# A change to a kernel

A Trainium2 kernel in raw Bass. Each change is traced through the code before it is run; then its result is given, and at the end why.

## The inputs

From the reference program:

~~~python
D_MODEL = 1024
BATCH = 1
SEQ = 256
DEPTH = 2
N_EVEN = (DEPTH + 1) // 2
N_ODD = DEPTH // 2
POOL_WINDOWS = (2, 4, 8, 16)
POOL_GROUPS = 4
POOL_WIDTH = D_MODEL // 2
POOL_GDIM = POOL_WIDTH // POOL_GROUPS
SGU_GROUPS = 4
SGU_WIDTH = D_MODEL // 2
SGU_GDIM = SGU_WIDTH // SGU_GROUPS
SGU_CHUNK = 128
EVEN_IN = POOL_WIDTH + 2 * SGU_WIDTH
EVEN_MIX = POOL_WIDTH + SGU_WIDTH
NSA_HEADS = 8
NSA_KV_GROUPS = 2
NSA_HPG = NSA_HEADS // NSA_KV_GROUPS
NSA_HEAD_DIM = 64
NSA_WIDTH = NSA_HEADS * NSA_HEAD_DIM
NSA_KV_WIDTH = NSA_KV_GROUPS * NSA_HEAD_DIM
CMP_BLOCK = 32
CMP_STRIDE = 16
CMP_HIDDEN = 128
SEL_BLOCK = 64
SEL_TOPK = 16
WINDOW = 512
Q_BLOCK = 128
FORCE_SCORE = 1.0e4
ROPE_THETA = 500000.0
ROPE_DIM = NSA_HEAD_DIM // 4
RET_HEADS = 4
RET_HEAD_DIM = 128
RET_WIDTH = RET_HEADS * RET_HEAD_DIM
RET_CHUNK = 128
RET_THETA = 10000.0
ODD_IN = NSA_WIDTH + 6 * NSA_KV_WIDTH + 3 * NSA_HEADS + 4 * RET_WIDTH
ODD_MIX = NSA_WIDTH + RET_WIDTH
NEG_INF = -1.0e30
N_MOD = 9
def setup_inputs(seed=0):
    out = dict(first_inputs(seed))
    for name, value in second_inputs(seed + 1).items():
        if name != "x":
            out[name + "_2"] = value
    return out
def setup_inputs(seed=0):
    import zlib
    import numpy as np
    out = dict(_drawn_inputs(seed))
    spreads = {}
    factors = {'ev_sgu_ln_g': 2.706,
     'ev_sgu_ln_b': 6.956,
     'od_cmp_k_pos': 8.0,
     'norm_g_2': 4.208,
     'da_subln_2': 8.0,
     'ga_q_norm_2': 8.0,
     'ga_k_norm_2': 8.0}
    for name, (base, spread) in spreads.items():
        noise = np.random.default_rng([zlib.crc32(name.encode()), seed]).standard_normal(out[name].shape)
        drawn = base * np.exp(spread * noise) if base else spread * noise
        out[name] = __import__('jax').numpy.asarray(drawn.astype(out[name].dtype))
    for name, factor in factors.items():
        out[name] = (out[name] * factor).astype(out[name].dtype)
    return out
~~~

## The kernel

This version passes the check below. Parts that the changes do not touch are left out, as marked.

~~~python
from collections import namedtuple
from contextlib import ExitStack
from dataclasses import dataclass
from typing import Any
import numpy as np
import concourse.bass as bass
from concourse import mybir
P = 128
D = 1024
KD = D // P
T = 256
F = 2816
KF = F // P
BLK = KD * 2 * P
# ... lines 15 to 19 left out
CHUNKS = ((0, 8), (8, 16), (16, 22))
SHORT_FIRST = ((0, 6), (6, 14), (14, 22))
MAIN, _at = {}, 0
for _name, _n in [("ev_in", 6), ("ev_out", 4), ("gu0", GU), ("od_in", 14), ("od_out", 4), ("gu1", GU), ("gu2", GU),
                  ("da_in", 12), ("da_out", 4), ("gu3", GU), ("gu4", GU), ("ga_in", 6), ("ga_out", 4), ("gu5", GU)]:
    MAIN[_name] = _at
    _at += _n
VEC_COLS = {}
# ... lines 28 to 36 left out
class Between:
    def __init__(self):
        self.marks, self.later = {}, {}
    def at(self, step, job):
# ... lines 41 to 66 left out
def build(nc, A, out):
    fp32, f32r, i32 = mybir.dt.float32, mybir.dt.float32r, mybir.dt.int32
    ACT, ALU, AX = mybir.ActivationFunctionType, mybir.AluOpType, mybir.AxisListType.X
    MUL, ADD, SUB, MAX = ALU.mult, ALU.add, ALU.subtract, ALU.max
    with ExitStack() as ctx:
        def sb(name, shape, dt=fp32):
            return ctx.enter_context(nc.sbuf_tensor(name, shape, dt))
        HX, HC = sb("HX", [P, KD, T]), sb("HC", [P, KD, T])
        WHI = [sb(f"whi{s}", [P, BLK], f32r) for s in range(HIS)]
        with ExitStack() as g:
            RAW = [g.enter_context(nc.sbuf_tensor(f"raw{s}", [P, BLK], fp32)) for s in range(SLOTS)]
        WLO = [sb(f"wlo{s}", [P, BLK], f32r) for s in range(SLOTS)]
        with ExitStack() as g:
# ... lines 80 to 91 stand in the diff
        SQ2, SQC = sb("sqx", [P, 2 * T]), [sb("sqc", [P, T])[:, :]]
        SQX = [SQ2[:, s * T:(s + 1) * T] for s in range(2)]
        DIAGX = sb("diagx", [P, T])
        SUMX, SUMC = [sb(f"sumx{n}", [P, T]) for n in "yhg"], [sb(f"sumc{n}", [P, T]) for n in "yhg"]
        VEC = sb("VEC", [P, NVEC])
        MOD = sb("MOD", [P, 144, 2])
        GA = sb("GA", [P, 2 * 6 * KD * 2])
        SMALL = sb("SMALL", [P, 128])
# ... lines 100 to 102 left out
        BANK = [ctx.enter_context(nc.psum_tensor(f"bank{n}", [P, 512], fp32)) for n in range(8)]
# ... lines 104 to 109 left out
        for n in names:
            sems[n] = ctx.enter_context(nc.semaphore(n))
        block = ctx.enter_context(nc.Block())
        def vec(name, a=0, n=None):
            at, size = VEC_COLS[name]
# ... lines 115 to 133 left out
        X = Lane("x", 0, HX, HNX, YX, GX, TMPX, SQX, DIAGX[:, :], *(s[:, :] for s in SUMX), 0,
                 (BANK[2], BANK[3], BANK[0], BANK[1]), (BANK[0], BANK[1]), (BANK[3], BANK[4]), BANK[2], BANK[3], False, False)
        C = Lane("c", 1, HC, HNC, YC, GC, TMPC, SQC, TMPC[1][:, 0:T], *(s[:, :] for s in SUMC), 64,
                 None, (BANK[6], BANK[7]), (BANK[7], BANK[6]), BANK[7], BANK[6], True, True)
        plan, ordinal, mains = [], {}, []
        def bisect_right(numbers, n):
            a, b = 0, len(numbers)
            while a < b:
# ... lines 142 to 147 stand in the diff
            taken, split_at, opened, jobs, behind = [], [0, 0, 0], [None], {}, [0]
            free, passed, gains_known = {}, set(), {}
            def up(name, n=1):
                count[name] += n
                return Mark(sems[name], count[name])
            def now(name):
                return Mark(sems[name], count[name])
            def on(eng, *marks):
                if eng is None:
                    return False
                for m in marks:
                    if m is not None:
                        eng.wait_ge(*m)
                return True
            def done(n):
                return Mark(sems["block_done"], n + 1)
            def load_weights():
                for n, (array, index, size, _) in enumerate(plan):
                    if n >= SLOTS:
                        sp.wait_ge(sems["block_done"], n - SLOTS + 1)
                    src = A[array][index[0]][:, index[1]:index[1] + size] if isinstance(index, tuple) else A[array][index]
                    sp.dma_start(RAW[n % SLOTS][:, 0:size], src).then_inc(sems[f"w_in{n % SLOTS}"], 16)
            def splits(n, last=False, most=None, apart=False, reach=3):
                other_half()
                near = bisect_right(mains, n)
                while split_at[0] < len(mains) and mains[split_at[0]] <= n + (reach if split_at[0] <= near else 2) \
                        and (split_at[0] < HIS or mains[split_at[0] - HIS] <= n - 1) and (most is None or split_at[0] < most):
                    q, m = split_at[0], mains[split_at[0]]
                    if act:
                        act.wait_ge(sems[f"w_in{m % SLOTS}"], 16 * (m // SLOTS + 1))
                        if q >= HIS:
                            act.wait_ge(*done(mains[q - HIS]))
                        size = plan[m][2]
                        NS.activation(WHI[q % HIS][:, 0:size], RAW[m % SLOTS][:, 0:size], ACT.Copy).then_inc(sems["w_hi"], 1)
# ... lines 182 to 191 left out
            def other_half():
# ... lines 193 to 195 left out
                if dve:
                    size = plan[m][2]
                    half = size // 2
                    NV.tensor_tensor(WLO[m % SLOTS][:, half:size], RAW[m % SLOTS][:, half:size],
                                     WHI[q % HIS][:, half:size].bitcast(fp32), SUB).then_inc(sems["w_lo"], 1)
                split_at[2] = split_at[1]
            def take(tag, array, index, size=BLK, split=True):
                while opened[0] not in (None, tag):
                    step("c")
                n = len(taken)
                taken.append((array, index, size, split))
                return n
            def landed(n):
                if pe and plan[n][3]:
# ... lines 210 to 230 stand in the diff
                        splits(n, last, apart=True)
                    if m == 0 and tiles == 2:
                        opened[0] = S.tag
                        yield ("d",)
                    opened[0] = None
                other_half()
                if mm is not None:
                    mm.then_inc(sems["block_done"], 1)
# ... lines 239 to 248 left out
            def settle(S):
                last = jobs.pop(S.tag, None)
                if last:
                    last()
            def halves(bank):
                return bank[:, 0:T], bank[:, T:2 * T]
            def first_blocks(S, n, dst, hi, lo):
                LAG = 5
                landed(n)
                for j in range(KD + LAG):
                    for m in range(2):
                        if j < KD and on(pe, None if m else hi[j]):
                            for w in range(2):
                                product(dst[0][:, m * T:(m + 1) * T], n, m * P, j, S.HN, 0, j, w, j == 0 and m == 0 and w == 0, False, True)
                    for m in range(2):
                        if 1 <= j <= KD and on(pe, None if m else lo[j - 1]):
                            mm = product(dst[0][:, m * T:(m + 1) * T], n, m * P, j - 1, S.HN, 1, j - 1, 0, False, j == KD, True)
                            if j == KD and m == 1:
                                mm.then_inc(sems["block_done"], 1)
                    if j == LAG:
                        splits(n)
                        landed(n + 1)
                    for m in range(2):
                        for w, xp in ((0, 0), (1, 0), (0, 1)) if j >= LAG and pe else ():
                            k = j - LAG
                            mm = product(dst[1][:, m * T:(m + 1) * T], n + 1, m * P, k, S.HN, xp, k, w, k == 0 and m == 0 and (w, xp) == (0, 0),
                                         k == KD - 1 and xp == 1, True)
                        if j == KD + LAG - 1 and m == 1 and pe:
                            mm.then_inc(sems["block_done"], 1)
                splits(n + 1)
            ALL = [(k, k) for k in range(KD)]
            def put_out(S, src, k, gain, *ready):
                t, first = S.tag, k == 0
                sq, gg, ev = up(f"{t}_sq"), up(f"{t}_gg"), up(f"{t}_evac")
                if on(act, *ready, *((*free.get((t, "sums"), ()), *free.get((t, "gain"), ())) if first else ())):
                    if not first and k > len(S.SQ):
                        act.wait_ge(sems[f"{t}_sq_sum"], count[f"{t}_sq_sum"] + 1 - len(S.SQ))
                    NS.activation(S.YY if first else S.SQ[k % len(S.SQ)], src, ACT.Square).then_inc(sq.sem, 1)
                    if k > 1:
                        act.wait_ge(sems[f"{t}_gg_sum"], count[f"{t}_gg_sum"])
                    NS.activation(S.GG if first else S.DIAG, src, ACT.Square, scale=gain(k)).then_inc(gg.sem, 1)
                    NS.activation(S.Y[:, k, :], src, ACT.Copy, scale=gain(k)).then_inc(ev.sem, 1)
                part = S.TMP[1][:, T:2 * T] if S.lag else S.TMP[0][:, 0:T]
                if first:
                    hs = up(f"{t}_hg_sum")
                    if on(dve, ev, *free.get((t, "sums"), ())):
                        NV.tensor_tensor(S.HG, S.H[:, k, :], S.Y[:, k, :], MUL).then_inc(hs.sem, 1)
                else:
                    hs0, gs0, ss0 = now(f"{t}_hg_sum"), now(f"{t}_gg_sum"), now(f"{t}_sq_sum")
                    ss, hg, gs, hs = up(f"{t}_sq_sum"), up(f"{t}_hg"), up(f"{t}_gg_sum"), up(f"{t}_hg_sum")
                    if on(dve, sq, ss0 if k > 1 else None):
                        NV.tensor_tensor(S.YY, S.YY, S.SQ[k % len(S.SQ)], ADD).then_inc(ss.sem, 1)
                    if on(dve, gg, gs0 if k > 1 else None):
                        NV.tensor_tensor(S.GG, S.GG, S.DIAG, ADD).then_inc(gs.sem, 1)
                    if on(dve, ev, hs0):
                        NV.tensor_tensor(part, S.H[:, k, :], S.Y[:, k, :], MUL).then_inc(hg.sem, 1)
                        dve.wait_ge(*hg)
                        NV.tensor_tensor(S.HG, S.HG, part, ADD).then_inc(hs.sem, 1)
                return ev
            def linear(S, name, blocks, dst, ready=(), first=None, gain=None, waits=None):
                marks, base, n_out = [], MAIN[name], 0
# ... lines 310 to 316 left out
                for j, (b, at, *alone) in enumerate(blocks):
                    tiles = 1 if alone else 2
                    if first is None or j >= 2:
                        yield ("D",)
                        n = take(S.tag, "w_main", base + b)
                        banks = (S.pair[j % 2], S.pair[j % 2])
                        dsts = halves(banks[0])
                        if gain is not None and not S.lag:
                            banks = S.tiles[2 * (j % 2)], S.tiles[2 * (j % 2) + 1]
                            dsts = banks[0][:, 0:T], banks[1][:, 0:T]
                        on(pe, *ready, *(free.get(x.name) for x in banks))
                        tile = up(f"{S.tag}_tile") if gain is not None else None
                        yield from two_tiles(S, n, dsts, S.HN, ALL, True, True, None if j else waits, tile, tiles, gain is not None and j == len(blocks) - 1)
                        at_n = n
                    else:
                        banks, at_n, tile = (S.pair[j],) * 2, n + j, None
                    def job(banks=banks, at_n=at_n, at=at, tile=tile, tiles=tiles):
                        if gain is not None:
                            for m in range(2):
                                src = banks[m][:, 0:T] if not S.lag else halves(banks[m])[m]
                                free[banks[m].name] = put_out(S, src, at + m, gain, done(at_n) if m or S.lag else tile)
                            marks.append(free[banks[1].name])
                            return
                        ev = up(f"{S.tag}_evac")
                        if on(act, done(at_n), *free.get((S.tag, "dst"), ())):
                            NS.activation(dst[:, at:at + tiles, :].rearrange("p a b -> p (a b)"), banks[0][:, 0:tiles * T], ACT.Copy).then_inc(ev.sem, 1)
                        free[banks[0].name] = ev
                        marks.append(ev)
# ... lines 345 to 353 stand in the diff
                    while lows:
                        lows.pop(0)()
                for c, pairs in enumerate(chunks):
                    for p in pairs:
                        gate, up_ = S.pair
                        if p == 0 and not S.chunked:
                            yield ("F",)
                            n = take(t, "w_main", base)
# ... lines 362 to 371 left out
                        def silu(p=p, ng=ng):
                            flush()
                            th, read = up(f"{t}_tanh"), up(f"{t}_gate_read")
                            if on(act, done(ng), held.get(p % 2)):
                                NS.activation(S.TMP[p % 2][:, :], gate[:, :], ACT.Tanh, scale=0.5).then_inc(th.sem, 1)
                            if on(dve, th):
                                NV.scalar_tensor_tensor(S.TMP[p % 2][:, :], S.TMP[p % 2][:, :], 1.0, gate[:, :], ADD, MUL).then_inc(read.sem, 1)
                            free[gate.name] = held["read", p % 2] = read
                        after(S, silu)
                        if nu is None:
                            yield ("D",)
# ... lines 383 to 389 stand in the diff
                                NV.scalar_tensor_tensor(S.TMP[p % 2][:, :], S.TMP[p % 2][:, :], 0.5, up_[:, :], MUL, MUL).then_inc(ud.sem, 1)
                            free[up_.name] = ud
                            g = [x[:, kt:kt + 2, :].rearrange("p a b -> p (a b)") for x in S.G]
                            if on(act, ud, down_done):
                                NS.activation(g[0], S.TMP[p % 2][:, :], ACT.Copy).then_inc(hi.sem, 1)
                            def low():
                                if on(dve, hi):
                                    NV.tensor_tensor(g[1], S.TMP[p % 2][:, :], g[0].bitcast(fp32), SUB).then_inc(lo.sem, 1)
                            lows.append(low)
                            held[p % 2] = lo
                            lo_marks[kt // 2] = lo
# ... lines 401 to 405 left out
                    if not S.chunked:
                        for mp in range(4):
                            banks = S.tiles[2 * (mp % 2)], S.tiles[2 * (mp % 2) + 1]
                            for cc, (k0, k1) in enumerate(SHORT_FIRST):
                                yield ("D",)
                                n = take(t, "w_down", (4 * which + mp, k0 * 2 * P), (k1 - k0) * 2 * P)
                                if cc == 0:
                                    on(pe, *(free.get(b.name) for b in banks))
                                ks = [(k - k0, k) for k in range(k0, k1)]
                                waits = {k: [lo_marks[k // 2]] for k in range(k0, k1) if k % 2 == 0} if mp == 0 else None
                                tile = up(f"{t}_tile") if cc == 2 else None
                                yield from two_tiles(S, n, [b[:, 0:T] for b in banks], S.G, ks, cc == 0, cc == 2, waits, tile, 2, mp == 3 and cc == 2)
# ... lines 418 to 424 stand in the diff
                        n = take(t, "w_down", (4 * which + mp, k0 * 2 * P), (k1 - k0) * 2 * P)
                        on(pe, free.get(bank.name))
                        ks = [(k - k0, k - k0) for k in range(k0, k1)]
                        waits = {k: [lo_marks[k // 2]] for k in range(0, k1 - k0, 2)} if mp == 0 else None
                        yield from two_tiles(S, n, halves(bank), S.G, ks, True, True, waits)
                        down_done = done(n)
                        def partial(mp=mp, n=n, bank=bank, c=c):
                            y = S.Y[:, 2 * mp:2 * mp + 2, :].rearrange("p a b -> p (a b)")
                            if c == 0:
                                free[bank.name] = ev = up("act_step")
                                if on(act, done(n), *free.get((t, "dst"), ())):
# ... lines 436 to 451 stand in the diff
                    NS.activation(dst, sums, ACT.Sqrt, bias=vec("eps6"), scale=1.0 / D).then_inc(root.sem, 1)
                if on(dve, root):
                    NV.reciprocal(dst, dst).then_inc(inv.sem, 1)
                return inv
            def table_of(func):
                if act:
                    NS.activation(SMALL[:, 126:127], vec("eps6"), func)
            def totals_of(dst, at, buf, n, start=True, stop=True):
# ... lines 460 to 474 left out
            def add_up(S, buf, bank, at, *ready):
                total = up(f"{S.tag}_total")
                if on(pe, *ready, free.get(bank.name)):
                    totals_of(bank, at, buf, T // 4).then_inc(total.sem, 1)
                return total
            N4 = T // 4
            def square_sum(S, loads):
# ... lines 482 to 484 left out
                for j in range(2):
# ... lines 486 to 488 left out
                    if on(dve, sq):
                        NV.tensor_reduce(part[j], halves_[j].rearrange("p k t -> p t k"), AX, ADD).then_inc(summed.sem, 1)
                    sums.append(summed)
                    yield ("L", 2.0 if t == "x" else 4.5)
                tot, kept = up(f"{t}_total"), up("dve_step")
# ... lines 494 to 497 left out
                if on(dve, tot):
                    NV.tensor_copy((HHC if S.lag else HHX)[:, 0:N4], bank[:, 0:N4]).then_inc(kept.sem, 1)
                free[bank.name] = kept
                return kept
            def norm(S, post, pre, ready, mod=(), opening=False, then=None):
# ... lines 503 to 506 left out
                if post:
# ... lines 508 to 523 left out
                    if pre:
                        a1, a2, a3, a4, a5 = (up("dve_step") for _ in range(5))
                        if on(dve, tot_h):
                            NV.tensor_tensor(rms_h, sum_h[:, 0:N4], rms, MUL).then_inc(a1.sem, 1)
                            dve.wait_ge(*a1)
                            NV.scalar_tensor_tensor(rms_h, sum_h[:, N4:2 * N4], 2.0, rms_h, MUL, ADD).then_inc(a2.sem, 1)
# ... lines 530 to 532 left out
                            NV.tensor_tensor(hh, hh, rms_h, ADD).then_inc(a4.sem, 1)
# ... lines 534 to 537 left out
                def scale(k):
                    sc = up(f"{t}_scaled")
                    if on(dve, rs_y if k == 0 else None, back[k - 2] if k >= 2 else None):
                        NV.tensor_tensor(S.TMP[k % 2][:, 0:T], S.Y[:, k, :], S.wide_y[:, 0:T], MUL).then_inc(sc.sem, 1)
# ... lines 542 to 560 left out
                first = scale(0) if ahead_of_root else None
# ... lines 562 to 577 left out
                gain, shift = pre
                his, los, sc = [], [], None
                for j in range(KD + 3):
# ... lines 581 to 591 left out
                    if 0 <= k < KD:
                        no, hi = up(f"{t}_normed"), up(f"{t}_hn_hi")
# ... lines 594 to 602 left out
                    if k >= 0:
                        lo = up(f"{t}_hn_lo")
# ... lines 605 to 620 left out
            def keep_split(S, src, k, cols, *ready):
                hi, lo = up(f"{S.tag}_hn_hi"), up(f"{S.tag}_hn_lo")
# ... lines 623 to 627 left out
            def turn(tiles, rot, cos, sin, bank, j, *ready):
                turned, part, straight, done_ = up("pe_step"), up("dve_step"), up("dve_step"), up("dve_step")
                n = tiles.shape[1]
                swapped, kept = (x[:, 0:n * T].rearrange("p (a b) -> p a b", a=n) for x in (bank, TMPX[j % 2]))
# ... lines 632 to 640 left out
            def swap_halves(tiles, half, j, *ready):
                swapped = up(f"swapped{j}", 16 * P // half)
                kept = TMPX[j][:, 0:2 * T].rearrange("p (a b) -> p a b", a=2)
# ... lines 644 to 649 left out
            def turn_halves(tiles, swapped, cos, sin, j):
                part, straight, done_ = up("dve_step"), up("dve_step"), up("dve_step")
                kept = TMPX[j][:, 0:2 * T].rearrange("p (a b) -> p a b", a=2)
# ... lines 653 to 659 left out
            def by_token(src, dst, banks, *ready):
                for g, j in enumerate(range(0, len(src), 4)):
                    bank, n = banks[g % len(banks)], min(4, len(src) - j)
                    turned, kept = up("pe_step"), up("act_step")
# ... lines 664 to 671 left out
            def tile_norm(S, pairs, gain, factor, ready, eps, sums, banks, keep=False, alike=True):
                n, last = len(pairs), {}
# ... lines 674 to 711 left out
                def scale_pair(j):
# ... lines 713 to 723 left out
                    if keep:
                        hi = up(f"{S.tag}_hn_hi")
# ... lines 726 to 728 left out
                def keep_low(j):
                    lo = up(f"{S.tag}_hn_lo")
# ... lines 731 to 746 left out
            def head_steps(S, tiles, gain, factor, square, diag_in, inv_at, totals, spread, kept_by, keep_at=None):
# ... lines 748 to 779 left out
                def normed():
# ... lines 781 to 788 left out
                    if keep_at is not None:
                        hi, lo = up(f"{S.tag}_hn_hi"), up(f"{S.tag}_hn_lo")
# ... lines 791 to 797 left out
            def attend(S, units, scale, PB, PT, neg_lam, ready, score_bank, turn_bank, out_bank, between, unit_ready=None, values=()):
                exps, mult, trans, copied, pv = {}, {}, {}, {}, {}
# ... lines 800 to 803 left out
                NEGM, MAXM, SUM, CO = 0, 6, 12, 18
# ... lines 805 to 884 left out
            def attend_context(units, scale, PB, PT, neg_lam, ready):
                S0, S1, base, n = BANK[6], BANK[7], C.col + 12, len(units)
                NEGM, MAXM, SUM, CO = (SMALL[:, base + 2 * j:base + 2 * j + 2] for j in range(4))
# ... lines 888 to 944 left out
            def post(S, L, j):
                return lambda k: column(GA, (L * 6 + 3 + j) * KD * 2 + S.seq, 2, k)
# ... lines 947 to 1064 left out
            def want(label):
                while label not in passed:
                    step("a" if ahead["c"] == "W" else "c")
                    if ahead["c"] == "W":
                        step("c")
# ... lines 1070 to 1073 left out
            def x_sequence():
# ... lines 1075 to 1272 left out
                def blocks_of(kv, *ready):
                    blk = up("dve_step", 2)
                    src = Z[:, 4 + kv, :]
# ... lines 1276 to 1344 left out
                turned, th = up("pe_step"), up("act_step")
# ... lines 1346 to 1373 left out
                probs, mult, trans, copied, pv, o_kept = {}, {}, {}, {}, {}, {}
# ... lines 1375 to 1397 left out
                for it in range(len(units) + 3):
# ... lines 1399 to 1464 left out
                    if v >= 0:
# ... lines 1466 to 1468 left out
                        if on(pe, copied[v], free.get(OB.name) if hf == 0 else None):
                            dst = OB[h64, 0:P]
# ... lines 1471 to 1492 left out
                for hh_ in range(2):
# ... lines 1494 to 1498 left out
                    if on(dve, tot):
                        NV.scalar_tensor_tensor(o2, bank[:, :], -1.0 / P, o2, MUL, ADD).then_inc(cen.sem, 1)
# ... lines 1501 to 1509 left out
                y = yield from linear(X, "od_out", OUT, None, waits=mixed, gain=gain1("mix_post", 1))
# ... lines 1511 to 1559 left out
                both = (slice(0, 64), slice(64, P))
# ... lines 1561 to 1567 left out
                between.at(4, lambda: turn_late(6))
                o = yield from attend(X, units, 0.125, PB, PT, LAM, kv_ready["kv0"],
                                      lambda u, a: (BANK[2 * (u % 2) + a], 0), BANK[4], BANK[5], between, lambda u: [roped[u // 4 * 2]], turned_v)
                paused.discard("a")
                passed.add("x_da")
                x = yield from tile_norm(X, [YX[:, h:h + 2, :] for h in range(0, 8, 2)], lambda h: vec("subln"), 1.0 - LAMBDA_INIT, [o], vec("eps6"), BANK[4], BANK[2:4], True)
                free["x", "gain"] = need(0, 5)
                y = yield from linear(X, "da_out", OUT, None, waits={2 * j: [x[1][j]] for j in range(4)}, gain=post(X, 0, 1))
# ... lines 1576 to 1586 stand in the diff
                VTX = piece(4, P)
                PB = [piece(2, 2 * T) for _ in range(3)]
                PT = [piece(2 * T) for _ in range(2)]
                CS = piece(2, T)
                in_tab = up("in_tab", 16)
                y = [now("x_evac")]
                if on(act, *y):
                    act.dma_start(CS, A["tab_ga"]).then_inc(in_tab.sem, 16)
# ... lines 1595 to 1599 left out
                tiles = [0, 4, 6, 8, 10]
                steps = [head_steps(X, Z[:, t:t + 2, :], vec("q_norm" if t else "k_norm"), None, YX[:, 6:8, :].rearrange("p a q -> p (a q)"), SQ2[:, :], 96 + 4 * i,
(BANK[3], 0), (BANK[2], 0), shared) for i, t in enumerate(tiles)]
# ... lines 1603 to 1605 left out
                    moved[i] = swap_halves(Z[:, tiles[i]:tiles[i] + 2, :], 64, i % 2, steps[i][3]["done"])
# ... lines 1607 to 1645 left out
                y = yield from linear(X, "ga_out", OUT, None, waits={h: [mixed[h]] for h in range(8)}, gain=post(X, 1, 1))
# ... lines 1647 to 1657 left out
            def c_sequence():
# ... lines 1659 to 1663 left out
                free["c", "gain"] = yield from await_rows(0, 2)
# ... lines 1665 to 1685 left out
                if on(dve, in_lam):
# ... lines 1687 to 1690 left out
                    NV.tensor_reduce(LP[:, 1:2], LM[:, 2, :], AX, ADD).then_inc(l3.sem, 1)
                if on(act, l3):
                    NS.activation(LP[:, 2:4], LP[:, 0:2], ACT.Exp).then_inc(le.sem, 1)
                if on(dve, le):
                    NV.tensor_tensor(LP[:, 4:5], LP[:, 3:4], LP[:, 2:3], SUB).then_inc(l4.sem, 1)
                    dve.wait_ge(*l4)
                    NV.tensor_scalar(LP[:, 5:6], LP[:, 4:5], -LAMBDA_INIT, None, ADD).then_inc(l5.sem, 1)
                kv_ready["kv0"] = [zk[-1], vt, l5]
                passed.add("kv0")
                piece = carve(ARC, 8 * T, 16 * T)
                PB, PT = piece(2, T), piece(T)
                units = [(Z[:, h, qt * P:(qt + 1) * P], KC[:, h, :], [VC[:, 8 * c + h, :] for c in range(2)], YC[:, h, qt * P:(qt + 1) * P])
                         for h in range(8) for qt in range(2)]
                o = yield from attend_context(units, 0.125, PB, PT, LAM, [vt, l5, zq[-1]])
                x = yield from tile_norm(C, [YC[:, h:h + 2, :] for h in range(0, 8, 2)], lambda h: vec("subln"), 1.0 - LAMBDA_INIT, [o], vec("eps6"), BANK[7], BANK[6:7], True)
                free["c", "gain"] = yield from await_rows(0, 5)
                y = yield from linear(C, "da_out", [(m, 2 * m) for m in range(4)], None, waits={2 * j: [x[1][j]] for j in range(4)}, gain=post(C, 0, 1))
# ... lines 1708 to 1718 stand in the diff
                    yield ("W",)
                piece = carve(ARC, 0, 16 * T)
                Z = piece(2, T)
                zv = yield from linear(C, "ga_in", [(1, 0)], Z, ready=x[1])
                zk = yield from linear(C, "ga_in", [(0, 0)], KC)
                vt = by_token([Z[:, g, c * P:(c + 1) * P] for c in range(2) for g in range(2)], VC[:, 0:4, :], (BANK[6],), zv[-1])
                kn = yield from tile_norm(C, [KC[:, 0:2, :]], lambda j: vec("k_norm"), None, [zk[-1]], vec("eps6"), BANK[7], BANK[6:7])
# ... lines 1726 to 1770 left out
def axial(rot_dim, heads):
    rows = T // 64
    row = np.repeat(np.arange(rows), 64).astype(np.float32)
    col = np.tile(np.arange(64), rows).astype(np.float32)
# ... lines 1775 to 1777 left out
    both = np.stack([np.cos(ang), np.sin(ang)]).astype(np.float32)
    both = np.concatenate([both, both], axis=2)
# ... lines 1780 to 1790 left out
def tables():
# ... lines 1792 to 1799 left out
    same = np.where(rel[:, None] >= 0, np.exp(np.maximum(rel, 0)[:, None] * log_gamma[:, None]), 0)
# ... lines 1801 to 1810 left out
def kernel(**inputs):
    import concourse.bacc as bacc
    from concourse.bass_utils import run_bass_kernel_spmd
    I = {k: np.asarray(v) for k, v in inputs.items()}
# ... lines 1815 to 1833 left out
    down = [down_blocks(a) for a in (I["ffn_w_down"][0], I["ffn_w_down"][1], *I["ffn_w_out_2"].reshape(4, F, D))]
# ... lines 1835 to 1841 left out
    parts = dict(
# ... lines 1843 to 1869 left out
    A = {}
    for name, a in arrays.items():
        A[name] = nc.dram_tensor(name, a.shape, mybir.dt.from_np(a.dtype), kind="ExternalInput").ap()
# ... lines 1873 to 1876 left out
~~~

## The check

Each version is built for the chip and then run in the instruction-level simulator with its race detector on. The run must end, and the outputs must be finite and agree with the reference within bounds. A version can fail by a data race, a semaphore race, a deadlock, NaN or inf, wrong values, a read of memory that it has not written, or a refusal by the build. The simulator fills memory that was never written with NaN and refuses most reads of bytes that still belong to an earlier tile.

## Change 1, to the kernel above

~~~diff
--- before.py
+++ after.py
@@ -80,12 +80,15 @@
             HNX = [g.enter_context(nc.sbuf_tensor(f"HNX_{n}", [P, KD, T], f32r)) for n in ("hi", "lo")]
             GX = [g.enter_context(nc.sbuf_tensor(f"GX_{n}", [P, KF, T], f32r)) for n in ("hi", "lo")]
         AX_HN, AX_G = 2 * KD * T, 2 * KF * T
-        ARX = sb("ARX", [P, AX_HN + AX_G + KD * T])
-        YX = ARX[:, AX_HN + AX_G:AX_HN + AX_G + KD * T].rearrange("p (a b) -> p a b", a=KD)
-        HNC = [sb(f"HNC_{n}", [P, KD, T], f32r) for n in ("hi", "lo")]
+        AX_ALL, AC_ALL = AX_HN + AX_G + KD * T, 16 * T + KD * T
         with ExitStack() as g:
-            GC = [g.enter_context(nc.sbuf_tensor(f"GC_{n}", [P, 8, T], f32r)) for n in ("hi", "lo")]
-        ARC = sb("ARC", [P, 16 * T + KD * T])
+            ARX = g.enter_context(nc.sbuf_tensor("ARX", [P, AX_ALL], fp32))
+            HNC = [g.enter_context(nc.sbuf_tensor(f"HNC_{n}", [P, KD, T], f32r)) for n in ("hi", "lo")]
+            with ExitStack() as g2:
+                GC = [g2.enter_context(nc.sbuf_tensor(f"GC_{n}", [P, 8, T], f32r)) for n in ("hi", "lo")]
+            ARC = g.enter_context(nc.sbuf_tensor("ARC", [P, AC_ALL], fp32))
+        BOTH = sb("BOTH", [P, AX_ALL + AX_HN + AC_ALL])
+        YX = ARX[:, AX_HN + AX_G:AX_ALL].rearrange("p (a b) -> p a b", a=KD)
         YC = ARC[:, 16 * T:].rearrange("p (a b) -> p a b", a=KD)
         KC, VC = sb("KC", [P, 8, T]), sb("VC", [P, 16, P])
         TMPX, TMPC = [sb(f"tmpx{s}", [P, 2 * T]) for s in range(2)], [sb(f"tmpc{s}", [P, 2 * T]) for s in range(2)]
@@ -142,6 +145,14 @@
                 m = (a + b) // 2
                 a, b = (m + 1, b) if numbers[m] <= n else (a, m)
             return a
+        def of_both(at_x, at_c):
+            whole = BOTH[:, :].bitcast(f32r)
+            return bass.AP(tensor=whole.tensor, offset=whole.offset + at_x, ap=[list(whole.ap[0]), [at_c - at_x, 2], [1, T]])
+        def normed_of_both(xp, k):
+            return of_both((xp * KD + k) * T, AX_ALL + (xp * KD + k) * T)
+        def gated_of_both(xp, x_slot, c_slot):
+            at_c = AX_ALL + AX_HN + (8 * xp + c_slot) * T if c_slot < 8 else AX_HN + (KF * xp + c_slot + 10) * T
+            return of_both(AX_HN + (KF * xp + x_slot) * T, at_c)
         def program(pe=None, act=None, dve=None, pool=None, sp=None):
             count = dict.fromkeys(names, 0)
             NV, NS, NT, NG = nc.vector, nc.scalar, nc.tensor, nc.gpsimd
@@ -210,21 +221,21 @@
                     pe.wait_ge(sems["w_lo"], ordinal[n] + 1)
                 elif pe:
                     pe.wait_ge(sems[f"w_in{n % SLOTS}"], 16 * (n // SLOTS + 1))
-            def product(dst, n, col, k, x, xp, kx, w, start, stop, loose=False):
+            def product(dst, n, col, k, x, xp, kx, w, start, stop, loose=False, both=None):
                 return NT.matmul(dst, (WHI[ordinal[n] % HIS], WLO[n % SLOTS])[w][:, k * 2 * P + col:k * 2 * P + col + P],
-                                 x[xp][:, kx, :], start=start, stop=stop, skip_group_check=loose)
-            def three(dst, n, col, x, ks, start, stop, waits=None):
+                                 both(xp, kx) if both else x[xp][:, kx, :], start=start, stop=stop, skip_group_check=loose)
+            def three(dst, n, col, x, ks, start, stop, waits=None, both=None):
                 mm = None
                 for j, (k, kx) in enumerate(ks):
                     if on(pe, *(waits or {}).get(kx, ())):
                         for w, xp in ((0, 0), (0, 1), (1, 0)):
                             mm = product(dst, n, col, k, x, xp, kx, w, start and j == 0 and (w, xp) == (0, 0),
-                                         stop and j == len(ks) - 1 and w == 1)
+                                         stop and j == len(ks) - 1 and w == 1, False, both)
                 return mm
-            def two_tiles(S, n, dsts, x, ks, start, stop, waits=None, signal=None, tiles=2, last=False):
+            def two_tiles(S, n, dsts, x, ks, start, stop, waits=None, signal=None, tiles=2, last=False, both=None):
                 landed(n)
                 for m in range(tiles):
-                    mm = three(dsts[m], n, m * P, x, ks, start, stop, None if m else waits)
+                    mm = three(dsts[m], n, m * P, x, ks, start, stop, None if m else waits, both)
                     if mm is not None and m == 0 and signal is not None:
                         mm.then_inc(signal.sem, 1)
                     if m == 0:
@@ -345,9 +356,9 @@
                     after(S, job)
                 settle(S)
                 return marks
-            def ffn(S, which, gain, first):
+            def ffn(S, which, gain, first, parts=None):
                 t, base, lo_marks = S.tag, MAIN[f"gu{which}"], {}
-                chunks = [range(0, 4), range(4, 8), range(8, 11)] if S.chunked else [range(0, 11)]
+                chunks = parts or ([range(0, 4), range(4, 8), range(8, 11)] if S.chunked else [range(0, 11)])
                 down_done = None
                 held, lows = {}, []
                 def flush():
@@ -383,7 +394,7 @@
                             nu = take(t, "w_main", base + 2 * p + 1)
                             on(pe, free.get(up_.name))
                             yield from two_tiles(S, nu, halves(up_), S.HN, ALL, True, True)
-                        kt = 2 * p - 8 * c if S.chunked else 2 * p
+                        kt = 2 * (p - pairs[0]) if S.chunked else 2 * p
                         def keep(p=p, nu=nu, kt=kt, down_done=down_done):
                             ud, hi, lo = up(f"{t}_up_done"), up(f"{t}_g_hi"), up(f"{t}_g_lo")
                             if on(dve, done(nu), held["read", p % 2]):
@@ -418,7 +429,7 @@
                             for m in range(2):
                                 free[banks[m].name] = put_out(S, banks[m][:, 0:T], 2 * mp + m, gain, done(n) if m else tile)
                         continue
-                    k0, k1 = CHUNKS[c]
+                    k0, k1 = 2 * pairs[0], 2 * pairs[-1] + 2
                     for mp in range(4):
                         yield ("D",)
                         bank = S.pair[mp % 2]
@@ -436,16 +447,149 @@
                                     NS.activation(y, bank[:, :], ACT.Copy).then_inc(ev.sem, 1)
                                 held["y", mp] = ev
                                 return
-                            dst = y if c == 1 else S.TMP[0][:, :]
+                            dst = y if c == 1 or parts else S.TMP[0][:, :]
                             free[bank.name] = ev = up("dve_step")
                             if on(dve, done(n), held["y", mp], held.get("tmp") if c == 2 else None):
                                 NV.tensor_tensor(dst, y, bank[:, :], ADD).then_inc(ev.sem, 1)
                             held["y", mp] = ev
-                            if c == 2:
+                            if c == 2 and not parts:
                                 for m in range(2):
                                     held["tmp"] = put_out(S, S.TMP[0][:, m * T:(m + 1) * T], 2 * mp + m, gain, ev)
                         after(S, partial)
                     settle(S)
+                if parts:
+                    summed_c.update({mp: held["y", mp] for mp in range(4)})
+                    passed.add(f"c_at{which}")
+                    while f"both{which}" not in passed:
+                        yield ("W",)
+            summed_c = {}
+            def ffn_of_both(which, gain_x, gain_c, first, alone, groups):
+                base, held, lows, lo_marks, x_slot, c_slot = MAIN[f"gu{which}"], {}, [], {}, {}, {}
+                GATES, UPS = (BANK[0], BANK[1]), (BANK[2], BANK[3])
+                for m in range(2):
+                    x_slot.update({m: m, 2 + m: 16 + m, **{2 * p + m: 2 * p - 2 + m for p in range(2, alone)}})
+                for j, k in enumerate(range(2 * alone, KF)):
+                    x_slot[k], c_slot[k] = 2 + j, j % 12
+                def flush():
+                    while lows:
+                        lows.pop(0)()
+                def silu(banks, kept, ready):
+                    flush()
+                    for bank, tmp, mark in zip(banks, kept, ready):
+                        th, read = up("x_tanh"), up("x_gate_read")
+                        if on(act, mark, held.get(tmp.name)):
+                            NS.activation(tmp[:, :], bank[:, :], ACT.Tanh, scale=0.5).then_inc(th.sem, 1)
+                        if on(dve, th):
+                            NV.scalar_tensor_tensor(tmp[:, :], tmp[:, :], 1.0, bank[:, :], ADD, MUL).then_inc(read.sem, 1)
+                        free[bank.name] = held["read", tmp.name] = read
+                def keep(banks, kept, ready, dsts):
+                    for bank, tmp, mark, (ks, g_hi, g_lo) in zip(banks, kept, ready, dsts):
+                        ud, hi, lo = up("x_up_done"), up("x_g_hi"), up("x_g_lo")
+                        if on(dve, mark, held["read", tmp.name]):
+                            NV.scalar_tensor_tensor(tmp[:, :], tmp[:, :], 0.5, bank[:, :], MUL, MUL).then_inc(ud.sem, 1)
+                        free[bank.name] = ud
+                        src = tmp[:, :].rearrange("p (a b) -> p a b", a=2)
+                        if on(act, ud):
+                            NS.activation(g_hi, src, ACT.Copy).then_inc(hi.sem, 1)
+                        def low(g_hi=g_hi, g_lo=g_lo, src=src, hi=hi, lo=lo):
+                            if on(dve, hi):
+                                NV.tensor_tensor(g_lo, src, g_hi.bitcast(fp32), SUB).then_inc(lo.sem, 1)
+                        lows.append(low)
+                        held[tmp.name] = lo
+                        for k in ks:
+                            lo_marks[k] = lo
+                def x_tiles(p):
+                    at = x_slot[2 * p]
+                    return [((2 * p, 2 * p + 1), *(g[:, at:at + 2, :] for g in X.G))]
+                def both_tiles(p):
+                    return [((k,), *(gated_of_both(xp, x_slot[k], c_slot[k]) for xp in range(2))) for k in (2 * p, 2 * p + 1)]
+                def x_pair(p):
+                    gate, up_ = X.pair
+                    for b, bank in enumerate((gate, up_)):
+                        yield ("D",)
+                        n = take("x", "w_main", base + 2 * p + b)
+                        on(pe, free.get(bank.name))
+                        yield from two_tiles(X, n, halves(bank), X.HN, ALL, True, True)
+                        if b == 0:
+                            silu((gate,), (TMPX[p % 2],), (done(n),))
+                        else:
+                            keep((up_,), (TMPX[p % 2],), (done(n),), x_tiles(p))
+                def both_pair(p):
+                    kept = (TMPC, TMPX)[(p - alone) % 2]
+                    for b, banks in enumerate((GATES, UPS)):
+                        yield ("D",)
+                        n = take("x", "w_main", base + 2 * p + b)
+                        on(pe, *(free.get(bank.name) for bank in banks))
+                        tile = up("x_tile")
+                        yield from two_tiles(X, n, [bank[:, :].rearrange("p (a b) -> p a b", a=2) for bank in banks], None, ALL, True, True,
+                                             None, tile, both=normed_of_both)
+                        if b == 0:
+                            silu(banks, kept, (tile, done(n)))
+                        else:
+                            keep(banks, kept, (tile, done(n)), both_tiles(p))
+                def down(k0, k1, mp, banks, dsts, x, slots, both=None):
+                    cuts = (k0, k1) if k1 - k0 <= 8 else (k0, (k0 + k1) // 2, k1)
+                    for a, b in zip(cuts, cuts[1:]):
+                        yield ("D",)
+                        n = take("x", "w_down", (4 * which + mp, a * 2 * P), (b - a) * 2 * P)
+                        if a == k0:
+                            on(pe, *(free.get(bank.name) for bank in banks))
+                        waits = {slots[k]: [lo_marks[k]] for k in range(a, b)} if mp == 0 else None
+                        tile = up("x_tile") if b == k1 else None
+                        yield from two_tiles(X, n, dsts, x, [(k - a, slots[k]) for k in range(a, b)], a == k0, b == k1, waits, tile, both=both)
+                    return tile, done(n)
+                def both_down(pairs, opening, closing):
+                    k0, k1 = 2 * pairs[0], 2 * pairs[-1] + 2
+                    same = {k: k for k in range(k0, k1)}
+                    for mp in range(4):
+                        banks = (GATES, UPS)[mp % 2]
+                        ready = yield from down(k0, k1, mp, banks, [bank[:, :].rearrange("p (a b) -> p a b", a=2) for bank in banks], None, same,
+                                                lambda xp, k: gated_of_both(xp, x_slot[k], c_slot[k]))
+                        for m, (bank, mark) in enumerate(zip(banks, ready)):
+                            k, copied, added = 2 * mp + m, up("act_step") if opening else None, up("dve_step")
+                            if opening:
+                                if on(act, mark, *free.get(("x", "dst"), ())):
+                                    NS.activation(X.Y[:, k, :], bank[:, 0:T], ACT.Copy).then_inc(copied.sem, 1)
+                                if on(dve, copied, summed_c[mp]):
+                                    NV.tensor_tensor(C.Y[:, k, :], C.Y[:, k, :], bank[:, T:2 * T], ADD).then_inc(added.sem, 1)
+                            elif on(dve, mark, held["y", k]):
+                                NV.tensor_tensor(X.Y[:, k, :], X.Y[:, k, :], bank[:, 0:T], ADD)
+                                NV.tensor_tensor(C.Y[:, k, :], C.Y[:, k, :], bank[:, T:2 * T], ADD).then_inc(added.sem, 1)
+                            free[bank.name] = held["y", k] = added
+                            if closing:
+                                put_out(C, C.Y[:, k, :], k, gain_c, added)
+                yield ("F",)
+                n = take("x", "w_main", base)
+                take("x", "w_main", base + 1)
+                on(pe, *(free.get(bank.name) for bank in X.pair))
+                first_blocks(X, n, X.pair, *first)
+                silu(X.pair[:1], TMPX[:1], (done(n),))
+                keep(X.pair[1:], TMPX[:1], (done(n + 1),), x_tiles(0))
+                want(f"c_at{which}")
+                late = None
+                for g, pairs in enumerate(groups):
+                    for p in pairs:
+                        yield from both_pair(p)
+                        if late is not None:
+                            yield from both_down(late, True, False)
+                            late = None
+                    late = pairs
+                yield from x_pair(1)
+                flush()
+                yield from both_down(late, len(groups) == 1, True)
+                passed.add(f"both{which}")
+                for p in range(2, alone):
+                    yield from x_pair(p)
+                flush()
+                for mp in range(4):
+                    banks = X.tiles[2 * (mp % 2)], X.tiles[2 * (mp % 2) + 1]
+                    ready = yield from down(0, 2 * alone, mp, banks, [bank[:, 0:T] for bank in banks], X.G, x_slot)
+                    for m, (bank, mark) in enumerate(zip(banks, ready)):
+                        k, added = 2 * mp + m, up("dve_step")
+                        if on(dve, mark, held["y", k]):
+                            NV.tensor_tensor(X.Y[:, k, :], X.Y[:, k, :], bank[:, 0:T], ADD).then_inc(added.sem, 1)
+                        free[bank.name] = added
+                        put_out(X, X.Y[:, k, :], k, gain_x, added)
             def inverse_root(S, total, sums, dst, *ready):
                 root, inv = up(f"{S.tag}_root"), up(f"{S.tag}_rstd")
                 if on(act, total, *ready):
@@ -1576,11 +1720,11 @@
                 mods = need(0, 6, 7)
                 x = yield from norm(X, True, pre(X, 0, 2), y[-1:], mods, then=ACT.Tanh)
                 free["x", "gain"] = need(0, 8)
-                yield from ffn(X, 3, post(X, 0, 2), x)
+                yield from ffn_of_both(3, post(X, 0, 2), post(C, 0, 2), x, 6, (range(6, 11),))
                 mods = need(1, 0, 1)
                 x = yield from norm(X, True, pre(X, 1, 0), [now("x_evac")], mods, then=ACT.Tanh)
                 free["x", "gain"] = need(1, 2)
-                yield from ffn(X, 4, post(X, 1, 0), x)
+                yield from ffn_of_both(4, post(X, 1, 0), post(C, 1, 0), x, 4, (range(4, 7), range(7, 11)))
                 mods = need(1, 3, 4)
                 piece = carve(ARX, AX_HN, AX_HN + AX_G)
                 Z = piece(12, T)
@@ -1708,11 +1852,11 @@
                 mods = yield from await_rows(0, 6, 7)
                 x = yield from norm(C, True, pre(C, 0, 2), y[-1:], mods)
                 free["c", "gain"] = yield from await_rows(0, 8)
-                yield from ffn(C, 3, post(C, 0, 2), x)
+                yield from ffn(C, 3, post(C, 0, 2), x, (range(0, 4), range(4, 6)))
                 mods = yield from await_rows(1, 0, 1)
                 x = yield from norm(C, True, pre(C, 1, 0), [now("c_evac")], mods)
                 free["c", "gain"] = yield from await_rows(1, 2)
-                yield from ffn(C, 4, post(C, 1, 0), x)
+                yield from ffn(C, 4, post(C, 1, 0), x, (range(0, 4),))
                 mods = yield from await_rows(1, 3, 4)
                 x = yield from norm(C, True, pre(C, 1, 1), [now("c_evac")], mods)
                 while "x_da" not in passed:
~~~

### Trace

1. The diff, in order.
 - Allocation: ARX, HNC, GC and ARC go into a closed stack, and `BOTH` is opened over their bytes.
 - `of_both`, `normed_of_both`, `gated_of_both`: f32r views of two 256-column pieces.
 - `product`, `three`, `two_tiles`: a `both` argument.
 - `ffn`: `parts`, `kt`, `k0, k1`, `dst`, `summed_c`, labels `c_at{which}` and `both{which}`.
 - `ffn_of_both`: banks 0-3, TMPX, TMPC, GX, GC, YX, YC; semaphores x_tile, x_tanh, x_gate_read, x_up_done, x_g_hi, x_g_lo, act_step, dve_step.
 - Calls: X ffn 3 with alone 6 and group 6-10, X ffn 4 with alone 4 and groups 4-6 and 7-10, C with matching parts.

2. Do the addresses of `BOTH` agree with the old names? AX_HN = 4096, AX_G = 11264, AX_ALL = 4096+11264+2048 = 17408. HNC hi and lo are 2×2048 = 4096 = AX_HN words. GC is 4096 words and closes in `g2` before ARC opens, so it shares ARC's first 16T = 4096. AC_ALL = 6144. `BOTH` = 17408+4096+6144 = 27648 words, the sum of ARX, HNC and ARC, so the footprint does not grow. The released tensors are the newest ones, and the passing code already overlays released HNX and GX with ARX this way. All sizes are multiples of 1 KiB, so no padding shifts them.

3. Are the views right? `normed_of_both(1, 7)`: X at 15T, in HNX lo; C at AX_ALL + 15T, in HNC lo block 7. `gated_of_both`, c_slot below 8: AX_ALL + AX_HN + (8·xp + c)T, which is GC. c_slot 8 to 11: GX blocks 18 to 21. The step for c below 8 is 17408 + (c − x − 14·xp)·256, under 32768 elements. For c_slot 8 with x_slot 10 it is 8·256, positive. Dim 0 is the row step, and both pieces lie in the same partition, which is what the Trainium skill's SBUF page requires of later dims. Moving size is 2×256 = 512 columns, one 2 KiB bank of fp32 output, inside the TensorE limit.

4. Do slots collide? ffn 3: p = 0 takes 0,1; p = 1 takes 16,17; p = 2..5 take 2..9; k = 12..21 gives j = 0..9, x_slot 2..11, c_slot 0..9, with C pieces 8,9 in blocks 18,19. Slots 2..9 are rewritten by `x_pair(2..5)` after `both_down`. The ACT write waits `ud`, which waits `done(n)` of an up block that PE runs after the down matmuls, and matmuls complete in program order. ffn 4: k = 8..21 gives x_slot 2..15, c_slot 0..11,0,1. Pieces 0,1 return at p = 10, while `both_down` of 4..6 is emitted after `both_pair(7)`; the p = 10 write again waits a later PE mark. The reuse is ordered.

5. Are the low parts always emitted before somebody waits for them? `low` is deferred, but `silu` begins with `flush()`. Group 4..6 has its last low emitted in `both_pair(7)`'s silu, before its down. For the last group, `x_pair(1)` flushes p = 10 and the explicit `flush()` covers p = 1. In `silu`, ACT waits `held.get(tmp.name)`, a low already flushed. The list is first-in first-out, so x_g_lo counts match the DVE order. No cycle appears there.

6. Is TMPC free when X writes it? C's partial ffn ends with down blocks whose PE waits take the C low marks; ACT's first tanh into TMPC waits a `tile` mark from later PE work. At the closing, C's DIAG and part sit in TMPC[1]; `put_out` waits `added`, after PE waited the lows. HNC stays intact because C yields "W" until `both{which}`; its next norm starts from c_evac, downstream of all those matmuls.

7. Sums. In ffn 3, parts 0-3 and 4-5 leave C.Y with a copy and an add; `summed_c` is the DVE mark. In ffn 4 the single part leaves an ACT mark. Opening copies X's half on ACT, then DVE waits `copied` and `summed_c[mp]` and adds C's half; `added` therefore frees the bank from both readers, and ACT and DVE never touch it together. ffn 3 calls `both_down(late, True, True)`; ffn 4 calls it (True, False) then (False, True). Every k is summed once: C 0..11 + 12..21 and 0..7 + 8..21; X alone 0..2·alone−1 comes last.

8. In the non-opening branch `NV.tensor_tensor(X.Y[:, k, :], ...)` has no increment; only the C add that follows has one. Can a reader pass early? The final X add waits `held["y", k]`, the increment of the following DVE instruction. The Trainium skill says VectorE is strict FIFO and that the next op does not start until the pipe empties, so the second op's completion follows the first's. The same mark covers the first op's read of the bank.

9. In-place `put_out(X, X.Y[:, k, :], ...)`: two Squares read Y, then a Copy rewrites Y on the same ACT queue, with the product on DVE after `ev`. The values are the scaled sum wanted. put_out is called k = 0..7 in order for each lane, so its k-based counts hold. C's gain is set before C enters its ffn, hence before `c_at`.

10. PSUM groups: `three` starts only with a == k0 at the first product; each bank holds one group of full width, so no `start` clears another's bits. `down` of ten k is cut 12,17,22; twelve is cut 0,6,12; at most eight blocks each, inside BLK. Waits are keyed by `slots[k]`, the same key as kx.

11. Does tracing stall? `want("c_at3")` steps C, whose path to that label waits for rows only, served by "a"; C's `x_da` wait comes after ffn 4, and X passes `x_da` earlier. C's loop on `both3` ends before X wants `c_at4`. The scheduler's lines are left out, but "W" loops exist in the passing code.

12. Weighing: no fault was met. The riskiest new access is the PE read through `BOTH` of HNC bytes written under HNC; C's own blocks already waited for those bytes on the same PE queue, and `want(f"c_at{which}")` puts the reads after them. Second is the unmarked DVE add, closed by `held["y", k] = added`. The forecast is a pass, with remaining doubt over the build's view of the overlaid f32r name.

Verdict before the run: it passes the check (chance of passing: 72 in 100).

### Result

The version read memory that it had not written, or went out of bounds.

~~~text
RuntimeError: Attempt to read data for sbuf tensor BOTH (id: 29) accessed memory that's potentially conflicting with
  - HNX_hi (line 80, 
~~~

## Trying a fix

The message, cut after "line 80, ", refuses a read of `BOTH` (id 29) because the bytes conflict with `HNX_hi`. For most reads the name that wrote bytes last must be the name that reads them: `norm` likely writes X's halves through `X.HN`, which is `HNX`, and C's through `HNC`; then the first `both_pair` passes `both=normed_of_both`, and the matmul reads those bytes as `BOTH`. The added `BOTH = sb(...)` gives the right addresses but a new owner. Equal bytes are not enough, and no semaphore mends it. A repair has to give each half one owner. Making `HNX`, `GX`, `HNC` and `GC` views of an f32r `BOTH` does so at the allocation. `ARX` and `ARC` stay separate overlays, as their fp32 data is written and read under their own names.

~~~diff
--- before.py
+++ after.py
@@ -77,16 +77,15 @@
             RAW = [g.enter_context(nc.sbuf_tensor(f"raw{s}", [P, BLK], fp32)) for s in range(SLOTS)]
         WLO = [sb(f"wlo{s}", [P, BLK], f32r) for s in range(SLOTS)]
-        with ExitStack() as g:
-            HNX = [g.enter_context(nc.sbuf_tensor(f"HNX_{n}", [P, KD, T], f32r)) for n in ("hi", "lo")]
-            GX = [g.enter_context(nc.sbuf_tensor(f"GX_{n}", [P, KF, T], f32r)) for n in ("hi", "lo")]
         AX_HN, AX_G = 2 * KD * T, 2 * KF * T
         AX_ALL, AC_ALL = AX_HN + AX_G + KD * T, 16 * T + KD * T
         with ExitStack() as g:
             ARX = g.enter_context(nc.sbuf_tensor("ARX", [P, AX_ALL], fp32))
-            HNC = [g.enter_context(nc.sbuf_tensor(f"HNC_{n}", [P, KD, T], f32r)) for n in ("hi", "lo")]
-            with ExitStack() as g2:
-                GC = [g2.enter_context(nc.sbuf_tensor(f"GC_{n}", [P, 8, T], f32r)) for n in ("hi", "lo")]
+            g.enter_context(nc.sbuf_tensor("HNC_room", [P, AX_HN], f32r))
             ARC = g.enter_context(nc.sbuf_tensor("ARC", [P, AC_ALL], fp32))
-        BOTH = sb("BOTH", [P, AX_ALL + AX_HN + AC_ALL])
+        BOTH = sb("BOTH", [P, AX_ALL + AX_HN + AC_ALL], f32r)
+        def halves_of_both(at, n):
+            return [BOTH[:, at + s * n * T:at + (s + 1) * n * T].rearrange("p (a b) -> p a b", a=n) for s in range(2)]
+        HNX, GX = halves_of_both(0, KD), halves_of_both(AX_HN, KF)
+        HNC, GC = halves_of_both(AX_ALL, KD), halves_of_both(AX_ALL + AX_HN, 8)
         YX = ARX[:, AX_HN + AX_G:AX_ALL].rearrange("p (a b) -> p a b", a=KD)
         YC = ARC[:, 16 * T:].rearrange("p (a b) -> p a b", a=KD)
@@ -147,5 +146,5 @@
             return a
         def of_both(at_x, at_c):
-            whole = BOTH[:, :].bitcast(f32r)
+            whole = BOTH[:, :]
             return bass.AP(tensor=whole.tensor, offset=whole.offset + at_x, ap=[list(whole.ap[0]), [at_c - at_x, 2], [1, T]])
         def normed_of_both(xp, k):
~~~

Single-lane writes and paired reads of the halves now name one tensor, at unchanged offsets: 0, 4096, 17408 and 21504 words. `HNC_room` holds 4096 words, so `ARC` keeps its place and the total stays 27648. New risk lies in left-out lines that use a half as a tensor handle instead of a view. The refused read may also have hidden a later fault, such as the DVE add without its own increment. A pass is somewhat more likely than not. Chance of passing: 66 in 100.

The patched version passed the check.

The run confirms that one owner for each half satisfies the simulator's ownership test; the patched version was not run on a chip. The addresses and waits in the printed lines do the same as before, so the patch quiets the check and gives up nothing of the change. The diff settles the reader: of the accesses through `BOTH`, only the products of `both_pair` with `normed_of_both` read the bytes of `HNX_hi`. That `norm` writes those bytes through `X.HN`, and that all data in `ARX` and `ARC` is written and read under their own names, rest on left-out lines. The `GX` and `GC` views were not tested alone.

## Why change 1 failed

The rule, from the stated check and the message, is that the simulator refuses most reads of bytes that still belong to another tensor, even where addresses and order agree.

Before the change, the printed products read `S.HN` and `S.G` under their own names, and the printed writers of the gated pieces used `S.G`. `ARX` and `ARC` lay over some of these bytes too, but no printed line reads through them what `S.HN` or `S.G` wrote.

An engine operand is one start address with steps, by the Trainium skill's SBUF page. A chip would read the same bytes in both versions, so the repair cures no hardware fault.

The trace in hindsight. Step 12 named the right kind of access, "the PE read through `BOTH` of HNC bytes written under HNC", and closed it by order alone: "`want(f"c_at{which}")` puts the reads after them". Order does not change which tensor owns the bytes.

Step 2's sentence "the passing code already overlays released HNX and GX with ARX this way" is true. It shows only that the bytes may be shared, not that one tensor may read what another wrote. Searching the diff for writers through `BOTH` finds only the gated pieces, which `keep` writes through `gated_of_both`. No printed line writes the normed blocks that way, and this search would have shown the gap.

Step 8 leaned on the pipe emptying. The skill's VectorE page also says that this DRAIN is no data-visibility fence and that an op not held starts earlier, so that ground was too strong. The patched version leaves that pair of adds as it was, and its simulator pass settles nothing for the chip. Step 10's "each bank holds one group of full width" is false outside the paired blocks. `x_pair` puts two 256-column groups in one bank through `halves(bank)`, and the last X down fills only `bank[:, 0:T]`. In `x_pair` the second group's `start` does clear the first group's bits, but harmlessly, since the first group is complete by then.

The address arithmetic of steps 2 and 3 recounts correctly.

To carry over. When a change reads existing buffers through a new tensor laid over their bytes, check through which tensor each byte was last written as well as that the addresses and waits agree; this simulator refuses most reads through one allocated tensor of bytes that still belong to another, while views of one tensor may share them.
